# A change to a kernel

A Trainium2 kernel in raw Bass. Each change is traced through the code before it is run; then its result is given, and at the end why.

## The inputs

From the reference program:

~~~python
D_MODEL = 1024
BATCH = 1
SEQ = 1024
DEPTH = 1
BRANCH_WIDTH = D_MODEL // 2
N_BRANCHES = 3
GM_CHUNK = 128
GM_GROUPS = 8
GM_GROUP_DIM = BRANCH_WIDTH // GM_GROUPS
DN_HEADS = 4
DN_HEAD_DIM = BRANCH_WIDTH // DN_HEADS
DN_CHUNK = 64
CONV_WIDTH = 4
SB_HEADS = 8
SB_HEAD_DIM = BRANCH_WIDTH // SB_HEADS
SB_BLOCK = 128
D_FF = 4 * D_MODEL
NORM_EPS = 1e-6
PROJ_SIZES = (BRANCH_WIDTH, BRANCH_WIDTH, BRANCH_WIDTH, BRANCH_WIDTH, BRANCH_WIDTH, BRANCH_WIDTH, DN_HEADS, DN_HEADS, BRANCH_WIDTH, BRANCH_WIDTH, BRANCH_WIDTH, N_BRANCHES * D_MODEL)
P_IN = 9 * BRANCH_WIDTH + 2 * DN_HEADS + N_BRANCHES * D_MODEL
kernel_name = "hybrid_gated_gmlp_deltanet_stickbreaking"
_drawn_inputs = setup_inputs
def setup_inputs(seed: int = 0) -> dict:
    key = jax.random.key(seed)
    ks = jax.random.split(key, 16)
    f32 = jnp.float32
    nrm = lambda k, shp: jax.random.normal(k, shp, f32)
    x = nrm(ks[0], (BATCH, SEQ, D_MODEL))
    norm_g = 1.0 + 0.05 * nrm(ks[1], (DEPTH, 4, D_MODEL))
    w_in = nrm(ks[2], (DEPTH, D_MODEL, P_IN)) * D_MODEL ** -0.5
    b_in = 0.01 * nrm(ks[3], (DEPTH, P_IN))
    sgu_ln_g = 1.0 + 0.05 * nrm(ks[4], (DEPTH, BRANCH_WIDTH))
    sgu_ln_b = 0.01 * nrm(ks[5], (DEPTH, BRANCH_WIDTH))
    w_spatial = nrm(ks[6], (DEPTH, GM_GROUPS, GM_CHUNK, GM_CHUNK)) * GM_CHUNK ** -0.5
    b_spatial = 1.0 + 0.05 * nrm(ks[7], (DEPTH, GM_GROUPS, GM_CHUNK))
    conv_w = nrm(ks[8], (DEPTH, CONV_WIDTH, 3 * BRANCH_WIDTH)) * CONV_WIDTH ** -0.5
    a_log = jnp.log(jax.random.uniform(ks[9], (DEPTH, DN_HEADS), f32, 1.0, 16.0))
    dt = jnp.exp(jax.random.uniform(ks[10], (DEPTH, DN_HEADS), f32, float(np.log(1e-3)), float(np.log(1e-1))))
    dt_bias = dt + jnp.log(-jnp.expm1(-dt))
    dn_norm_g = 1.0 + 0.05 * nrm(ks[11], (DEPTH, DN_HEAD_DIM))
    w_branch = nrm(ks[12], (DEPTH, N_BRANCHES, BRANCH_WIDTH, D_MODEL)) * BRANCH_WIDTH ** -0.5
    w_out = nrm(ks[13], (DEPTH, D_MODEL, D_MODEL)) * D_MODEL ** -0.5
    w_ff1 = nrm(ks[14], (DEPTH, D_MODEL, D_FF)) * D_MODEL ** -0.5
    w_ff2 = nrm(ks[15], (DEPTH, D_FF, D_MODEL)) * D_FF ** -0.5
    return {"x": x, "norm_g": norm_g, "w_in": w_in, "b_in": b_in,
            "sgu_ln_g": sgu_ln_g, "sgu_ln_b": sgu_ln_b, "w_spatial": w_spatial, "b_spatial": b_spatial,
            "conv_w": conv_w, "a_log": a_log, "dt_bias": dt_bias, "dn_norm_g": dn_norm_g,
            "w_branch": w_branch, "w_out": w_out, "w_ff1": w_ff1, "w_ff2": w_ff2}
def setup_inputs(seed=0):
    import zlib
    import numpy as np
    out = dict(_drawn_inputs(seed))
    spreads = {}
    factors = {'b_in': 4.605, 'sgu_ln_g': 4.056, 'sgu_ln_b': 8.0, 'b_spatial': 2.834, 'dn_norm_g': 2.815}
    for name, (base, spread) in spreads.items():
        noise = np.random.default_rng([zlib.crc32(name.encode()), seed]).standard_normal(out[name].shape)
        drawn = base * np.exp(spread * noise) if base else spread * noise
        out[name] = jnp.asarray(drawn.astype(out[name].dtype))
    for name, factor in factors.items():
        out[name] = (out[name] * factor).astype(out[name].dtype)
    return out
~~~

## The kernel

This version passes the check below. Parts that the changes do not touch are left out, as marked.

~~~python
import concourse.bass as bass
from concourse import mybir
from contextlib import ExitStack
import numpy as np
P = 128
D = 1024
S = 1024
KT = D // P
HALF = 512
BW = 512
EPS = 1e-6
NCH = S // P
# ... lines 13 to 31 left out
C_ID, C_UPI, C_UPS, C_LOI, C_LEV = 0, 1, 2, 3, 4
N_LEV = 7
N_CONST = C_LEV + N_LEV
# ... lines 35 to 45 left out
def hybrid_decoder_layer(nc, xT, w_stream, w_bd, w_spT, cols_in, consts_in, outT):
# ... lines 47 to 58 left out
    def sb(name, shape, dt=f32):
        return scope[0].enter_context(nc.sbuf_tensor(name, shape, dt))
    def sem(name):
        return top.enter_context(nc.semaphore(name))
    with top:
        consts = sb("consts", [P, N_CONST, P])
        cols = sb("cols", [P, N_COLS])
        ident = consts[:, C_ID, :]
# ... lines 67 to 69 left out
        up_incl, up_strict, lo_incl = consts[:, C_UPI, :], consts[:, C_UPS, :], consts[:, C_LOI, :]
# ... lines 71 to 73 left out
        act_hi = sb("act_hi", [P, KT, S], f32r)
        act_lo = sb("act_lo", [P, KT, S], f32r)
        bd_g = sb("bd_g", [P, 4, NCH])
# ... lines 77 to 82 stand in the diff
        stage = [sb(f"stage{s}", [P, S]) for s in range(2)]
        rstd0 = sb("rstd0", [P, S])
        scope[0] = ExitStack()
# ... lines 86 to 88 left out
        with scope[0]:
# ... lines 90 to 98 left out
            bd = sb("bd", [P, NCH, 8])
            bt = [sb(f"bt{s}", [P, 4, NCH]) for s in range(5)]
            bd_rows = sb("bd_rows", [4 * NCH, 2, P])
        scope[0] = ExitStack()
        with scope[0]:
# ... lines 104 to 106 left out
            d_gB = sb("d_gB", [P, NCH, P])
            d_bB = sb("d_bB", [P, NCH, P])
            d_eg = sb("d_eg", [P, NCH, P])
            d_dt = sb("d_dt", [P, NCH, P])
            d_at = sb("d_at", [P, NCH, P])
            d_qk = sb("d_qk", [P, NCH, P])
            d_kb = sb("d_kb", [P, NCH, P])
# ... lines 114 to 131 stand in the diff
            a_vT = sb("a_vT", [P, S])
            a_v = sb("a_v", [P, NCH, P])
# ... lines 134 to 144 left out
        with scope[0]:
# ... lines 146 to 148 left out
            g_vt = sb("g_vt", [P, NCH, P])
# ... lines 150 to 205 left out
        z_bank = [bank("z0"), bank("z1")]
        c_bank = bank("cumsum")
        o_bank = bank("attn_out")
        d_bank = [bank("dn0"), bank("dn1")]
        y_bank = [o_bank, c_bank]
        ones_set, cols_loaded = sem("ones_set"), sem("cols_loaded")
        loaded = sem("loaded")
        raw_loaded = [sem(f"raw_loaded{s}") for s in range(2)]
        hi_ready = [sem(f"hi_ready{s}") for s in range(2)]
        lo_ready = [sem(f"lo_ready{s}") for s in range(2)]
# ... lines 216 to 224 left out
        x_ss, x_ln, x_root = sem("x_ss"), sem("x_ln"), sem("x_root")
# ... lines 226 to 231 left out
        dn_zsilu, dn_osq, dn_ks, dn_qs = (sem(n) for n in ("dn_zsilu", "dn_osq", "dn_ks", "dn_qs"))
        dn_prod = [sem(f"dn_prod{g}") for g in range(2)]
# ... lines 234 to 240 stand in the diff
        rows_stored, dn_rows = sem("rows_stored"), sem("dn_rows")
        vT_loaded, at_loaded, at_vt, at_v = sem("vT_loaded"), sem("at_loaded"), sem("at_vt"), sem("at_v")
# ... lines 243 to 291 left out
        def load_weights(sp, n, s, back=0):
# ... lines 293 to 355 left out
        def store_projection(sp, n, s, early=False, shift=0):
# ... lines 357 to 364 left out
        def sp_block(sp, n, s, early=False):
# ... lines 366 to 442 left out
        NBK = len(BLOCKS)
# ... lines 444 to 453 left out
            return s0 + n == P * b + P
        def oldest(x):
# ... lines 456 to 474 stand in the diff
        def o_use(i):
            return dn_use(i, NDS + 2 if i < 3 else NDS)
        SG_SLOTS = [26, 8, 8, 8] + [9.75] * 8
        AT_SLOTS = [0.0, 4.0, 0.0, 6.0]
        for X in range(4 * NBK):
            near = [block_of(v % NBK)[3] / HALF for v in range(X, X + LEAD + 1) if v < 4 * NBK]
            w = 0.8 + 4.0 * sum(near) / len(near)
            first = 0.0 if X % NBK else 1.6
            AT_SLOTS += [first, w - first]
# ... lines 484 to 529 left out
        HALVES, LOADED, NEEDS = {}, {}, {}
# ... lines 531 to 627 left out
        def _(sp):
# ... lines 629 to 698 left out
            def load_rows(h):
                for r, rows in enumerate((d_gB, d_bB)):
                    sp.dma_start(rows[:].rearrange("p n c -> p (n c)"), rowsT[r, h][None, :].broadcast_to([P, S])).then_inc(dn_rows, 16)
# ... lines 702 to 705 left out
            def store_head(h):
                sp.wait_ge(dn_out, 2 * h + 2)
                sp.dma_start(yT[4 + h], d_o).then_inc(dn_yst, 16)
# ... lines 709 to 713 left out
            for i in range(4):
                for b in range(6):
                    n, s = PAIR_DN + 3 * i + b // 2, b % 2
                    load_weights(sp, n + 1, s, back=-dn_shift(n + 1))
                    if b == 4 and i < 3:
                        for g in range(2):
                            sp.wait_ge(dn_taken[g], 1 + dn_use(i, DN_STAGES.index(f"y{N_LEV - 1}")))
# ... lines 721 to 725 left out
                    if b == 0 and i:
                        store_head(i - 1)
# ... lines 728 to 734 stand in the diff
            store_head(3)
            for T in range(2):
# ... lines 737 to 741 left out
            for b in range(7):
# ... lines 743 to 747 left out
                if b == 1:
                    sp.wait_ge(dn_yst, 1 + 64)
# ... lines 750 to 846 left out
            def load_raw(c):
# ... lines 848 to 859 left out
                one = w[0][:, k1] if p in (1, 6, 7) else w[0][:, k2] if p in (2, 3) else w[1][:, k2]
# ... lines 861 to 940 left out
        def _(act):
# ... lines 942 to 1015 left out
            def keep(Y):
# ... lines 1017 to 1020 left out
                nc.scalar.activation(a_keep[Y % 4][:, 0:n], a_b[Y % 4][:, 0:n], ACT.Identity, scale=-1.0, bias=1.0).then_inc(keep_ready, 1)
            def take_turned(Y):
# ... lines 1023 to 1027 left out
                nc.scalar.activation(a_AT[u][X % 2][:, 0:n], d_bank[u][:, 0:n], ACT.Copy).then_inc(at_read, 1)
            for X in range(-LEAD, 4 * NBK + 1):
# ... lines 1030 to 1032 left out
                if X % NBK == 0 and X < 4 * NBK:
                    i = X // NBK
                    for hf in range(2):
                        act.wait_ge(at_vt, 2 * i + hf + 1)
                        act.wait_ge(av_done, 1 + X)
                        nc.scalar.activation(a_v[:, 4 * hf:4 * hf + 4, :], d_bank[hf][:].rearrange("p (n c) -> p n c", c=P),
                                             ACT.Copy).then_inc(at_v, 1)
# ... lines 1040 to 1056 left out
            def inverse_root(out, use, scale, done):
                for g in range(2):
                    act.wait_ge(dn_prod[g], use)
                    nc.scalar.activation(out[:, HALF * g:HALF * g + HALF], d_bank[g][:], ACT.Ln, scale=scale, bias=eps).then_inc(dn_taken[g], 1)
                for g in range(2):
                    act.wait_ge(dn_taken[g], 1 + use)
                nc.scalar.activation(out, out, ACT.Exp, scale=-0.5).then_inc(done, 1)
            def root_of(h, j):
                inverse_root(d_r[j][:], dn_use(h - 1, NDS + j) if h else 1 + j, 1.0, dn_root)
            def decay(h):
                act.wait_ge(dn_min, h + 1)
                nc.scalar.activation(d_dt[:], d_dt[:], ACT.Exp).then_inc(dn_eg, 1)
                if h:
                    act.wait_ge(dn_q, 2 * h)
                nc.scalar.activation(d_eg[:], d_gB[:], ACT.Exp).then_inc(dn_eg, 1)
            def tail(h):
                nc.scalar.activation(d_tail[:], d_tail[:], ACT.Exp).then_inc(dn_eg, 1)
# ... lines 1074 to 1079 stand in the diff
            root_of(0, 1)
            decay(0)
            tail(0)
            beside()
            for i in range(4):
                nxt = i < 3
                for x, name in enumerate(DN_STAGES):
# ... lines 1087 to 1102 stand in the diff
                    if n == 0:
                        act.wait_ge(dn_z, 16 * i + 16)
                        nc.scalar.activation(d_z[:], d_z[:], ACT.Silu).then_inc(dn_zsilu, 1)
# ... lines 1106 to 1114 left out
                    if n == 2:
                        exp_ln_tables()
# ... lines 1117 to 1122 stand in the diff
                nc.scalar.activation(d_kb[:, 4:8, :].rearrange("p n c -> p (n c)"), c_bank[:], ACT.Square).then_inc(dn_osq, 1)
                nc.scalar.activation(d_o[:, HALF:S], c_bank[:], ACT.Copy)
                beside()
                inverse_root(d_wt[:].rearrange("p n c -> p (n c)"), o_use(i), 1.0 / P, dn_oroot)
# ... lines 1127 to 1136 left out
            for hf in range(2):
                act.wait_ge(g_total, 2 + hf + 1)
                nc.scalar.activation(g_rstd[:, HALF * hf:HALF * hf + HALF], d_bank[hf][:], ACT.Ln, scale=1.0 / BW, bias=eps).then_inc(g_ln, 1)
            act.wait_ge(g_ln, 2)
            nc.scalar.activation(g_rstd[:], g_rstd[:], ACT.Exp, scale=-0.5).then_inc(g_root, 1)
            act_beside(act, b8)
            for b in range(4):
                for hf in range(2):
# ... lines 1145 to 1147 left out
                    nc.scalar.activation(g_vt[:, 4 * hf:4 * hf + 4, :], z_bank[hf][:].rearrange("p (n c) -> p n c", c=P), ACT.Copy).then_inc(g_vtr, 1)
# ... lines 1149 to 1157 left out
            for i in range(2):
                for q in range(6):
# ... lines 1160 to 1170 left out
                    if q % 3 == 2:
                        for dd in range(2):
# ... lines 1173 to 1175 left out
                            nc.scalar.activation(tile_of(act_hi, d), m_acc[:, dd, :], ACT.Copy).then_inc(mh_ready, 1)
# ... lines 1177 to 1370 left out
        def _(pe):
# ... lines 1372 to 1374 left out
            def sum0_product(hf):
                t = slice(HALF * hf, HALF * hf + HALF)
                pe.wait_ge(x_sum, 7 * hf + 7)
                nc.tensor.matmul(d_bank[hf][:], ones[:], sum0[:, t], start=True, stop=True).then_inc(x_ss, 1)
            first_banks = (g_bank, z_bank)
            for hf in range(2):
                pe.wait_ge(bank_read[hf], 1)
                t = slice(HALF * hf, HALF * hf + HALF)
                for k in range(KT):
                    for s in range(2):
                        first = hf == 0 and k == 0
# ... lines 1386 to 1415 left out
            for hf in range(2):
                t = slice(HALF * hf, HALF * hf + HALF)
                for k in range(KT):
                    nc.tensor.matmul(z_bank[hf][:], wbd_parts[:, k, :], act_hi[:, k, t], start=(k == 0), stop=False)
                    last = nc.tensor.matmul(z_bank[hf][:], wbd_parts[:, k, :], act_lo[:, k, t], start=False, stop=(k == KT - 1))
# ... lines 1421 to 1424 left out
            for n in range(NCH):
                for part in range(2):
# ... lines 1427 to 1432 stand in the diff
            product_half(pe, N_SB - 1, 1, 0, act_hi, act_lo, 2 * N_SB - 1)
            pe.wait_ge(small, 14)
            for r, t in enumerate((bd_gc, bd_beta)):
                last = nc.tensor.transpose(c_bank[0:4 * NCH, P * r:P * r + P], t[:].rearrange("p h n -> p (h n)"), ident)
# ... lines 1437 to 1441 left out
            def scores(X):
# ... lines 1443 to 1448 left out
                for u in range(2):
                    h = slice(64 * u, 64 * u + 64)
                    nc.tensor.matmul(z_bank[u][:, 0:n], a_q[i % 2][h, P * blk:P * blk + P], a_k[i % 2][h, s0:s0 + n],
# ... lines 1452 to 1459 left out
            def turn(Y):
# ... lines 1461 to 1482 left out
            for X in range(-LEAD, 4 * NBK + 1):
# ... lines 1484 to 1490 left out
                if 0 <= X < 4 * NBK:
                    turn(2 * X)
                    turn(2 * X + 1)
# ... lines 1494 to 1500 left out
            def squares_sum(g, sq, use):
                pe.wait_ge(dn_taken[g], use)
                nc.tensor.matmul(d_bank[g][:], ones[:], sq[:, HALF * g:HALF * g + HALF], start=True, stop=True).then_inc(dn_prod[g], 1)
# ... lines 1504 to 1509 left out
            for i in range(4):
                for x, name in enumerate(DN_STAGES):
                    for g in range(2):
                        pe.wait_ge(dn_taken[g], dn_use(i, x))
                        if name == "gram":
                            pe.wait_ge(dn_ks, i + 1)
                        if name == "qk":
# ... lines 1517 to 1527 stand in the diff
                                last = nc.tensor.matmul(o, chunk(d_x[1], n), chunk(d_x[1], n), start=True, stop=True)
                            elif name == "qk":
                                last = nc.tensor.matmul(o, chunk(d_x[1], n), chunk(d_q, n), start=True, stop=True)
                            elif name == "kT":
# ... lines 1532 to 1546 stand in the diff
                        beside()
                for n in range(NCH):
                    o = (z_bank[1] if n < 4 else c_bank)[:, P * (n % 4):P * (n % 4) + P]
                    if n == 1:
                        pe.wait_ge(dn_q, 2 * i + 2)
                        for g in range(2):
                            pe.wait_ge(dn_taken[g], 1 + dn_use(i, NDS - 1))
# ... lines 1554 to 1556 left out
                    last = nc.tensor.matmul(z_bank[0][:, 0:P], d_TT[:, n, :], d_vb[:, n, :], start=True, stop=(n == 0))
                    if n:
                        last = nc.tensor.matmul(z_bank[0][:, 0:P], d_wt[:, n, :], d_S[:], start=False, stop=True)
# ... lines 1560 to 1563 left out
                    if n < NCH - 1:
                        last = nc.tensor.matmul(z_bank[0][:, P:2 * P], d_kt[:, n, :], d_vn[:], start=True, stop=True)
# ... lines 1566 to 1581 left out
            def channel_sums(of):
                for hf in range(2):
                    nc.tensor.matmul(d_bank[hf][:], ones[:], of[:, HALF * hf:HALF * hf + HALF], start=True, stop=True).then_inc(g_total, 1)
# ... lines 1585 to 1628 left out
            for hf in range(2):
                for b, n, s in half_pass(PAIR_OUT + 4 * hf):
                    first = (hf, b) == (0, 0)
# ... lines 1632 to 1643 left out
            def seventh(m, p):
# ... lines 1645 to 1663 left out
                for k in range(4):
                    one = nc.tensor.matmul(o, hi[:, k0 + k, :], quarter(p, 0)[:, k, :], start=(k == 0 and p in (1, 2, 5)), stop=False, skip_group_check=True)
# ... lines 1666 to 1717 left out
        def _(dve):
            for hf in range(2):
                t = slice(HALF * hf, HALF * hf + HALF)
                for k in range(KT):
# ... lines 1722 to 1725 left out
                    nc.vector.scalar_tensor_tensor(pre_lo[:, k, t], x_sb[:, k, t], cols[:, V_NORM + k:V_NORM + k + 1], pre_hi[:, k, t].bitcast(f32),
                                                   ALU.mult, ALU.subtract).then_inc(x_lo, 1)
                    if (hf, k) == (0, 0):
                        first_lo(dve, 1, 0)
                    if k:
# ... lines 1731 to 1733 left out
                        nc.vector.tensor_tensor(sum0[:, t], sum0[:, t], sq0[c % 2][:], ALU.add).then_inc(x_sum, 1)
            dve.wait_ge(cols_loaded, 16)
            def scale_first(hf, s):
                t = slice(HALF * hf, HALF * hf + HALF)
                if s == 0:
                    dve.wait_ge(x_root, hf + 1)
# ... lines 1740 to 1743 left out
                nc.vector.tensor_tensor(stage[s][:, t], (g_bank if s == 0 else z_bank)[hf][:], rstd0[:, t], ALU.mult).then_inc(bank_read[hf], 1)
# ... lines 1745 to 1750 left out
            nc.vector.tensor_tensor(wbd_parts[:, :, 8:16], wbd[:], wbd_parts[:, :, 0:8].bitcast(f32), ALU.subtract).then_inc(small, 1)
            def normal_lower(k):
                dve.wait_ge(ht_hi, k + 1)
                nc.vector.tensor_tensor(act_lo[:, k, :], h_t[k % 2][:], act_hi[:, k, :].bitcast(f32), ALU.subtract).then_inc(ht_lo, 1)
            def normal_tile(k):
                if k >= 2:
                    dve.wait_ge(ht_lo, k - 1)
                nc.vector.tensor_tensor(h_t[k % 2][:], pre_hi[:, k, :].bitcast(f32), pre_lo[:, k, :].bitcast(f32), ALU.add).then_inc(ht_sum, 1)
# ... lines 1759 to 1761 left out
                nc.vector.tensor_tensor(h_t[k % 2][:], h_t[k % 2][:], rstd0[:], ALU.mult).then_inc(ht_ready, 1)
            dve.wait_ge(x_lo, 2 * KT)
            dve.wait_ge(x_root, 2)
            for n in range(1, N_PRE):
                for s in range(2):
                    for hf in range(2):
# ... lines 1768 to 1772 left out
                        elif (s, hf) == (0, 0):
# ... lines 1774 to 1777 left out
            for hf in range(2):
                dve.wait_ge(bd_mm, hf + 1)
# ... lines 1780 to 1785 stand in the diff
            dve.wait_ge(small, 4)
            nc.vector.tensor_tensor(bt[0][:], bd[:, :, 4:8].rearrange("p n h -> p h n"),
                                    cols[:, V_DTB:V_DTB + 4, None].broadcast_to([P, 4, NCH]), ALU.add).then_inc(small, 1)
            dve.wait_ge(small, 5)
            nc.vector.scalar_tensor_tensor(bt[1][:], bt[0][:], -1.0, bt[0][:], ALU.mult, ALU.min).then_inc(small, 1)
            dve.wait_ge(small, 9)
            nc.vector.scalar_tensor_tensor(bt[0][:], bt[0][:], 0.0, bt[2][:], ALU.max, ALU.add).then_inc(small, 1)
            dve.wait_ge(small, 10)
            nc.vector.scalar_tensor_tensor(bd_g[:], bt[0][:], -1.0, bt[3][:], ALU.mult, ALU.mult).then_inc(small, 1)
            split_lo(dve, N_SB, 0)
            dve.wait_ge(bd_mm, 4)
            nc.vector.tensor_copy(bd_gc[:].rearrange("p h n -> p (h n)"), z_bank[1][:, 0:32]).then_inc(small, 1)
            dve.wait_ge(small, 13)
            nc.vector.tensor_tensor(bd_egc[:], bt[4][:], bd_beta[:], ALU.mult).then_inc(small, 1)
            dve.wait_ge(bd_mm, 5)
            nc.vector.tensor_copy(bd_rows[:], c_bank[0:4 * NCH, 0:2 * P].rearrange("p (r c) -> p r c", c=P)).then_inc(small, 1)
# ... lines 1802 to 1805 left out
            nc.vector.tensor_tensor(a_past[:], lo_incl, ident, ALU.subtract).then_inc(masks_set, 1)
# ... lines 1807 to 1813 left out
            def convolve(h, k):
                j, tap = divmod(k, 4)
                w = cols[:, V_CONV + 16 * j + 4 * h + 3 - tap:V_CONV + 16 * j + 4 * h + 4 - tap]
                if tap == 0:
                    dve.wait_ge(dn_loaded, 48 * h + 48)
                    nc.vector.tensor_scalar(d_x[j][:], d_in[j][:, 3:3 + S], w, None, ALU.mult).then_inc(dn_conv, 1)
                else:
                    dve.wait_ge(dn_conv, 12 * h + k)
                    nc.vector.scalar_tensor_tensor(d_x[j][:], d_in[j][:, 3 - tap:3 - tap + S], w, d_x[j][:],
                                                   ALU.mult, ALU.add).then_inc(dn_conv, 1)
            b = Beside(PAIR_AT, AT_SLOTS, (ACT.Identity,) * 8)
            def product_of_later(Y):
# ... lines 1826 to 1832 left out
                nc.vector.tensor_tensor_scan(run[:, off:off + n][:, ::-1], a_keep[Y % 4][:, 0:n][:, ::-1], floor[:, ::-1],
                                             run[:, off + n:off + n + 1], ALU.mult, ALU.max).then_inc(p_ready, 1)
# ... lines 1835 to 1842 left out
            def mask(Y):
                X, u = divmod(Y, 2)
                i, x = divmod(X, NBK)
                n = block_of(x)[3]
                dve.wait_ge(a_raw, RAWS[NBK] * i + RAWS[x] + u + 1)
                a = a_A[Y % 4][:, n - P:n]
                nc.vector.tensor_tensor(a, a, a_past[:], ALU.mult).then_inc(a_ready, 1)
# ... lines 1850 to 1872 left out
            for j in range(2):
# ... lines 1874 to 1877 left out
                nc.vector.tensor_tensor(d_r[j][:], d_x[j][:], d_x[j][:], ALU.mult).then_inc(dn_sq, 1)
# ... lines 1879 to 1883 left out
            def mask(m, n=4):
                return m[:, None, :].broadcast_to([P, n, P])
            local = [3]
            def chained(ins):
                local[0] += 1
                ins.then_inc(dn_dve, 1)
                dve.wait_ge(dn_dve, local[0])
# ... lines 1891 to 1896 left out
            def scale_k(h):
                dve.wait_ge(dn_root, 2 * h + 2)
                nc.vector.scalar_tensor_tensor(d_x[1][:], d_x[1][:], 1.0, d_r[1][:], ALU.mult, ALU.mult).then_inc(dn_ks, 1)
            def scale_q(h):
                if h:
                    dve.wait_ge(dn_scan_mm, 16 * h)
                nc.vector.scalar_tensor_tensor(d_q[:], d_x[0][:], P ** -0.5, d_r[0][:], ALU.mult, ALU.mult).then_inc(dn_qs, 1)
            def decay_part(h):
                dve.wait_ge(dn_eg, 3 * h + 1)
                chained(nc.vector.tensor_tensor(d_dt[:], d_dt[:], mask(up_incl, NCH), ALU.mult))
            def decay_beta(h):
                chained(nc.vector.tensor_tensor(d_at[:], d_bB[:], d_dt[:], ALU.mult))
            def strict_part(h):
                chained(nc.vector.tensor_tensor(d_at[:], d_at[:], mask(up_strict, NCH), ALU.mult))
                dve.wait_ge(dn_eg, 3 * h + 3)
                chained(nc.vector.tensor_copy(d_last[:], d_eg[:, :, P - 1]))
            def finish_head(h):
                dve.wait_ge(dn_oroot, h + 1)
                nc.vector.scalar_tensor_tensor(d_o, d_o, cols[:, V_DNG:V_DNG + 1], d_wt[:].rearrange("p n c -> p (n c)"),
                                               ALU.mult, ALU.mult).then_inc(dn_out, 1)
                dve.wait_ge(dn_out, 2 * h + 1)
                dve.wait_ge(dn_zsilu, h + 1)
# ... lines 1919 to 1924 stand in the diff
            decay_part(0)
            decay_beta(0)
# ... lines 1927 to 1929 left out
            for i in range(4):
                nxt = i < 3
                for x, name in enumerate(DN_STAGES):
# ... lines 1933 to 1942 stand in the diff
                            nc.vector.tensor_tensor(d_qk[:, c, :], p3, d_dt[:, c, :], ALU.mult).then_inc(dn_taken[g], 1)
                        elif name == "kT":
                            nc.vector.tensor_tensor(d_kb[:, c, :], p3, per_row(bd_egc, i, c), ALU.mult)
# ... lines 1946 to 1962 stand in the diff
                        beside()
                for n in range(NCH):
                    dve.wait_ge(dn_scan_mm, 16 * i + 2 * n + 1)
                    nc.vector.tensor_copy(d_vn[:], z_bank[0][:, 0:P]).then_inc(dn_scan_ev, 1)
                    if n < NCH - 1:
                        dve.wait_ge(dn_scan_mm, 16 * i + 2 * n + 2)
                        if n == 0:
                            nc.vector.tensor_copy(d_S[:], z_bank[0][:, P:2 * P]).then_inc(dn_scan_ev, 1)
                        else:
                            dve.wait_ge(dn_scan_ev, 15 * i + 2 * n)
                            nc.vector.scalar_tensor_tensor(d_S[:], d_S[:], d_last[:, n:n + 1], z_bank[0][:, P:2 * P],
                                                           ALU.mult, ALU.add).then_inc(dn_scan_ev, 1)
# ... lines 1975 to 1995 left out
            nc.vector.tensor_tensor(g_sum[:], g_v[:, 0, :], g_v[:, 1, :], ALU.add).then_inc(g_added, 1)
            dve.wait_ge(g_load[1], 32)
            for b in range(2, 4):
                dve.wait_ge(g_added, b - 1)
                nc.vector.tensor_tensor(g_sum[:], g_sum[:], g_v[:, b, :], ALU.add).then_inc(g_added, 1)
            dve_beside(dve, b8)
            for hf in range(2):
                dve.wait_ge(g_total, hf + 1)
                nc.vector.tensor_scalar(g_mean[:, HALF * hf:HALF * hf + HALF], d_bank[hf][:], 1.0 / BW, None, ALU.mult).then_inc(g_means, 1)
            dve.wait_ge(g_means, 2)
            dve.wait_ge(dn_yst, 1 + 64)
            def less_mean(b):
                nc.vector.tensor_tensor(g_v[:, b, :], g_v[:, b, :], g_mean[:], ALU.subtract).then_inc(g_less, 1)
            def add_squares(b):
# ... lines 2010 to 2012 left out
                nc.vector.tensor_tensor(g_ssq[:], g_sq[0][:] if b == 1 else g_ssq[:], g_sq[b % 2][:], ALU.add).then_inc(g_sqadd, 1)
# ... lines 2014 to 2052 left out
            for i in range(2):
                for q in range(6):
                    n, s = PAIR_BR + 3 * i + q // 2, q % 2
                    for r in range(4):
# ... lines 2057 to 2064 left out
                        first = q % 3 == 0
# ... lines 2066 to 2138 left out
            def weights_sum(m, p):
                one, two = w_raw[0], w_raw[1]
# ... lines 2141 to 2165 left out
            def hidden(m, c):
# ... lines 2167 to 2175 left out
                if c == "21":
                    dve.wait_ge(st_mm, MM[m, 4])
                    whole = z_bank[m % 2][:]
                else:
# ... lines 2180 to 2184 left out
                    whole = f
                nc.vector.scalar_tensor_tensor(f, whole, 0.0, root_x1[:, half_of(int(c[1]) - 1)], ALU.max, ALU.mult).then_inc(st_f, 1)
            def hidden_sum(m, c):
# ... lines 2188 to 2192 left out
                one, two = {"t1": ("12", "11"), "t3": ("22", "12"), "t2": ("22", "t1"), "t4": ("21", "t2")}[c]
# ... lines 2194 to 2217 left out
            def chunk_sum(c):
# ... lines 2219 to 2221 left out
                one = raw_half(HALVES[c][0])
# ... lines 2223 to 2377 left out
        def _(pool):
            nc.gpsimd.memset(ones[:], 1.0).then_inc(ones_set, 1)
            nc.gpsimd.memset(eps, EPS).then_inc(ones_set, 1)
            end_phase(pool, 1)
            end_phase(pool, 2)
            for i in range(4):
                for lev in range(1, N_LEV):
                    for g in range(2):
# ... lines 2386 to 2395 stand in the diff
                            q3 = d_q[:, HALF * g:HALF * g + HALF].rearrange("p (n c) -> p n c", c=P)
                            pool.wait_ge(dn_prod[g], dn_use(i, DN_STAGES.index("qk")))
                            nc.gpsimd.tensor_tensor(q3, q3, d_eg[:, c, :], ALU.mult).then_inc(dn_q, 1)
            end_phase(pool, 3)
            pool.wait_ge(gw_load, 32)
            nc.gpsimd.tensor_tensor(g_w[:], g_w[:], up_incl[:, None, :].broadcast_to([P, 8, P]), ALU.mult).then_inc(g_masked, 1)
def kernel(x, norm_g, w_in, b_in, sgu_ln_g, sgu_ln_b, w_spatial, b_spatial, conv_w, a_log, dt_bias, dn_norm_g,
# ... lines 2403 to 2439 left out
    consts = np.stack([p == c, p <= c, p < c, p >= c, *levels], axis=1).astype(np.float32)
# ... lines 2441 to 2456 left out
~~~

## The check

Each version is built for the chip and then run in the instruction-level simulator with its race detector on. The run must end, and the outputs must be finite and agree with the reference within bounds. A version can fail by a data race, a semaphore race, a deadlock, NaN or inf, wrong values, a read of memory that it has not written, or a refusal by the build. The simulator fills memory that was never written with NaN and refuses most reads of bytes that still belong to an earlier tile.

## Change 1, to the kernel above

~~~diff
--- before.py
+++ after.py
@@ -77,6 +77,9 @@
         bd_beta = sb("bd_beta", [P, 4, NCH])
         bd_gc = sb("bd_gc", [P, 4, NCH])
         bd_egc = sb("bd_egc", [P, 4, NCH])
+        bd_sub = sb("bd_sub", [P, 4, NCH])
+        same_block = [None] + [consts[:, C_LEV + lev - 1, :] for lev in range(1, N_LEV)]
+        below_pair = consts[:, C_LEV + N_LEV - 1, :]
         early = ExitStack()
         early.__enter__()
         scope[0] = early
@@ -114,18 +117,20 @@
             d_kt = sb("d_kt", [P, NCH, P])
             d_vb = sb("d_vb", [P, NCH, P])
             d_TT = sb("d_TT", [P, NCH, P])
-            d_T = sb("d_T", [P, NCH, P])
+            d_out = sb("d_out", [P, NCH, P])
             d_wt = sb("d_wt", [P, NCH, P])
             d_r = [sb(f"d_r{s}", [P, S]) for s in range(2)]
             d_tail = sb("d_tail", [P, NCH])
             d_last = sb("d_last", [P, NCH])
             d_S = sb("d_S", [P, P])
             d_vn = sb("d_vn", [P, P])
-            sb("kept_attention", [P, 1944])
+            d_T = [rstd0[:].rearrange("p (n c) -> p n c", c=P), sb("d_T1", [P, NCH, P])[:]]
+            d_X = sb("d_X", [P, 4, P])
+            sb("kept_attention", [P, 408])
             d_in = [sb(f"d_in{s}", [P, 3 + S]) for s in range(3)]
             d_x.append(sb("d_x2", [P, S]))
-        d_X, d_B = d_gB, d_bB
-        d_o = d_T[:].rearrange("p n c -> p (n c)")
+        d_B = d_bB[:].rearrange("p n c -> p (n c)")
+        d_o = d_out[:].rearrange("p n c -> p (n c)")
         scope[0] = ExitStack()
         with scope[0]:
             a_q, a_k = [sb("a_q0", [P, S])], [sb("a_k0", [P, S])]
@@ -234,7 +239,8 @@
         dn_taken = [sem(f"dn_taken{g}") for g in range(2)]
         dn_dve, dn_out = sem("dn_dve"), sem("dn_out")
         dn_eg, dn_min = sem("dn_eg"), sem("dn_min")
-        dn_tt, dn_b = ([sem(f"{n}{g}") for g in range(2)] for n in ("dn_tt", "dn_b"))
+        dn_x, dn_b = ([sem(f"{n}{g}") for g in range(2)] for n in ("dn_x", "dn_b"))
+        lev_turned, lev_made, LMADE0, dn_sub = ones_set, cols_loaded, 16, x_root
         dn_scan_mm, dn_scan_ev = sem("dn_scan_mm"), sem("dn_scan_ev")
         dn_root, dn_oroot, dn_yst = sem("dn_root"), sem("dn_oroot"), sem("dn_yst")
         dn_z, dn_q = sem("dn_z"), sem("dn_q")
@@ -456,19 +462,33 @@
             return BLOCKS[x][1] == 0
         LAST_OF = [max(x for x in range(NBK) if BLOCKS[x][0] == p) for p in range(len(ORDER))]
         RAWS = [2 * sum(newest(v) for v in range(x)) for x in range(NBK + 1)]
-        DN_STAGES = ["gram", "qk", "kT", "vT", "t0"]
+        DN_STAGES = ["gram", "qk", "kT", "vT"]
         for lev in range(1, N_LEV):
-            DN_STAGES += [f"x{lev}", f"y{lev}"] + ([f"t{lev}"] if lev < N_LEV - 1 else [])
-        DN_STAGES += ["w"]
+            DN_STAGES += [f"x{lev}", f"y{lev}"]
+        DN_STAGES += ["turn", "w"]
         NDS = len(DN_STAGES)
         DN_USES = NDS + 3
-        def low_columns(t, lev):
-            return t.rearrange("p (b two i) -> p b two i", two=2, i=2 ** lev)[:, :, 0, :]
+        def split_columns(t, lev, high):
+            return t.rearrange("p (b two i) -> p b two i", two=2, i=2 ** lev)[:, :, high, :]
+        def halves(lev, g):
+            t = whole(d_T[lev % 2], slice(4 * g, 4 * g + 4))
+            return t[:, 0:256], t[:, 256:512]
+        def next_order(lev, g, high):
+            t = whole(d_T[(lev + 1) % 2], slice(4 * g, 4 * g + 4))
+            if lev == N_LEV - 1:
+                return t.rearrange("p (n two i) -> p n two i", two=2, i=64)[:, :, high, :]
+            return t.rearrange("p (b h two i) -> p h b two i", b=2, two=2, i=2 ** lev)[:, :, :, high, :]
+        def as_next(t, lev):
+            if lev == N_LEV - 1:
+                return t.rearrange("p (n i) -> p n i", i=64)
+            return t.rearrange("p (h b i) -> p h b i", b=2, i=2 ** lev)
+        def high_weights(lev, g):
+            return d_B[:, 512 * (lev % 2) + 256 * g:512 * (lev % 2) + 256 * g + 256]
         def whole(t, c):
             return t[:, c, :].rearrange("p n c -> p (n c)")
         DN_FUNCS = (ACT.Identity, ACT.Gelu, ACT.Identity) * 4
         DN_PRO = [11, 2, 6]
-        DN_HEAD = [2, 3, 1, 2, 1, 2, 1, 5] + [0, 2.72] * (NDS - 5) + [0, 1.5] + [1.2] * (2 * NCH) + [5]
+        DN_HEAD = [2, 3, 1, 2, 1, 2, 1, 5] + [0, 3.2] * (NDS - 5) + [0, 1.5] + [1.5] * (2 * NCH) + [5]
         DN_SLOTS = DN_PRO + DN_HEAD * 4
         def dn_use(i, x):
             return 2 + DN_USES * i + x + 1
@@ -728,7 +748,7 @@
                         load_z(i)
                     if b == 2 and i == 3:
                         for g in range(2):
-                            sp.wait_ge(dn_tt[g], 4)
+                            sp.wait_ge(dn_taken[g], 1 + dn_use(3, DN_STAGES.index("vT")))
                         load_v(0)
             load_weights(sp, PAIR_SG + 1, 0)
             load_v(1)
@@ -1074,6 +1094,7 @@
             for j in range(3):
                 silu(0, j)
             exp_ln_tables()
+            nc.scalar.activation(bd_sub[:], bd_g[:], ACT.Exp).then_inc(dn_sub, 1)
             beside()
             root_of(0, 0)
             beside()
@@ -1087,16 +1108,18 @@
                     for g in range(2):
                         c = slice(4 * g, 4 * g + 4)
                         p3 = d_bank[g][:].rearrange("p (n c) -> p n c", c=P)
-                        if name[0] in "xt" or name == "w":
-                            if name == "t0" and i:
-                                act.wait_ge(dn_yst, 1 + 16 * i)
+                        if name[0] == "x":
+                            lev = int(name[1:])
+                            act.wait_ge(*((dn_taken[g], 1 + dn_use(i, x - 1)) if lev > 1 else (dn_x[g], N_LEV * i + 1)))
+                            nc.scalar.activation(next_order(lev, g, 1), as_next(halves(lev, g)[1], lev), ACT.Copy)
+                        if name[0] == "x" or name in ("turn", "w"):
                             act.wait_ge(dn_prod[g], dn_use(i, x))
-                            dst = d_T if name == "t0" else d_TT if name[0] == "t" else d_wt
-                            if name[0] == "x":
-                                nc.scalar.activation(d_X[:, c, 0:64], d_bank[g][:, 0:256].rearrange("p (n c) -> p n c", c=64),
-                                                     ACT.Copy).then_inc(dn_taken[g], 1)
-                            else:
-                                nc.scalar.activation(dst[:, c, :], p3, ACT.Copy, scale=-1.0 if name == "w" else 1.0).then_inc(dn_taken[g], 1)
+                        if name[0] == "x":
+                            nc.scalar.activation(d_TT[:, 2 * g:2 * g + 2, :], p3[:, 0:2, :], ACT.Copy).then_inc(dn_taken[g], 1)
+                        elif name == "turn":
+                            nc.scalar.activation(d_TT[:, c, :], p3, ACT.Copy).then_inc(dn_taken[g], 1)
+                        elif name == "w":
+                            nc.scalar.activation(d_wt[:, c, :], p3, ACT.Copy, scale=-1.0).then_inc(dn_taken[g], 1)
                         beside()
                 for n in range(NCH):
                     beside()
@@ -1117,6 +1140,8 @@
                     beside()
                     if n == 3:
                         act.wait_ge(dn_scan_mm, 16 * i + 8)
+                        if i:
+                            act.wait_ge(dn_yst, 1 + 16 * i)
                         nc.scalar.activation(d_kb[:, 0:4, :].rearrange("p n c -> p (n c)"), z_bank[1][:], ACT.Square).then_inc(dn_osq, 1)
                         nc.scalar.activation(d_o[:, 0:HALF], z_bank[1][:], ACT.Copy)
                 act.wait_ge(dn_scan_mm, 16 * i + 16)
@@ -1427,6 +1452,10 @@
                     last = nc.tensor.matmul(c_bank[:, 8 * n:8 * n + 8], bdT[:, P * n:P * n + P], ident[0:16, 8 * part:8 * part + 8],
                                             start=(part == 0), stop=(part == 1))
             last.then_inc(bd_mm, 1)
+            for v in range(N_LEV - 1):
+                last = nc.tensor.transpose(z_bank[0][:, P * v:P * v + P] if v < 4 else z_bank[1][:, P * (v - 2):P * (v - 2) + P],
+                                           consts[:, C_LEV + v, :], ident)
+            last.then_inc(lev_turned, 1)
             pe_block(pe, N_SB - 1, 0, act_hi, act_lo, 0)
             pe.wait_ge(small, 11)
             nc.tensor.matmul(z_bank[1][:, 0:32], up_incl, bd_g[:].rearrange("p h n -> p (h n)"), start=True, stop=True).then_inc(bd_mm, 1)
@@ -1517,11 +1546,23 @@
                             pe.wait_ge(dn_qs, i + 1)
                         if name == "vT":
                             pe.wait_ge(dn_silu, 3 * i + 3)
-                        if name == "t0":
-                            pe.wait_ge(dn_tt[g], i + 1)
+                        if name == "x1":
+                            pe.wait_ge(dn_x[g], N_LEV * i + 1)
                         if name[0] == "x":
                             pe.wait_ge(dn_b[g], (N_LEV - 1) * i + int(name[1:]))
-                        for m in range(4):
+                        if name[0] == "y":
+                            pe.wait_ge(dn_x[g], N_LEV * i + 1 + int(name[1:]))
+                        for j in range(2 if name[0] in "xy" else 0):
+                            q, o = 2 * g + j, d_bank[g][:, P * j:P * j + P]
+                            if name[0] == "x":
+                                lev, of = int(name[1:]), slice(P * j, P * j + P)
+                                low, high = halves(lev, g)
+                                nc.tensor.transpose(o, high[:, of], ident)
+                                last = nc.tensor.matmul(d_bank[g][:, 256 + P * j:256 + P * j + P], high_weights(lev, g)[:, of], low[:, of],
+                                                        start=True, stop=True)
+                            else:
+                                last = nc.tensor.matmul(o, d_TT[:, q, :], d_X[:, q, :], start=True, stop=True)
+                        for m in range(0 if name[0] in "xy" else 4):
                             n = 4 * g + m
                             o = d_bank[g][:, P * m:P * m + P]
                             if name == "gram":
@@ -1532,15 +1573,8 @@
                                 last = nc.tensor.transpose(o, chunk(d_x[1], n), ident)
                             elif name == "vT":
                                 last = nc.tensor.transpose(o, chunk(d_x[2], n), ident)
-                            elif name[0] == "t":
-                                last = nc.tensor.transpose(o, (d_TT if name == "t0" else d_T)[:, n, :], ident)
-                            elif name[0] == "x":
-                                last = nc.tensor.matmul(d_bank[g][:, 64 * m:64 * m + 64], d_B[:, n, :], low_columns(d_T[:, n, :], int(name[1:])),
-                                                        start=True, stop=True)
-                            elif name == f"y{N_LEV - 1}":
-                                last = nc.tensor.matmul(d_bank[g][0:64, 64 * m:64 * m + 64], d_X[:, n, 0:64], d_TT[:, n, 64:P], start=True, stop=True)
-                            elif name[0] == "y":
-                                last = nc.tensor.matmul(d_bank[g][:, 64 * m:64 * m + 64], d_TT[:, n, :], d_X[:, n, 0:64], start=True, stop=True)
+                            elif name == "turn":
+                                last = nc.tensor.transpose(o, d_T[N_LEV % 2][:, n, :], ident)
                             else:
                                 last = nc.tensor.matmul(o, d_kb[:, n, :], d_TT[:, n, :], start=True, stop=True)
                         last.then_inc(dn_prod[g], 1)
@@ -1780,6 +1814,14 @@
                 nc.vector.tensor_copy(bdT[:, HALF * hf:HALF * hf + HALF], z_bank[hf][0:16, :]).then_inc(bdT_ready, 1)
             for s in range(2):
                 split_lo(dve, N_SB - 1, s)
+            dve.wait_ge(lev_turned, 3)
+            nc.vector.tensor_scalar(below_pair, z_bank[0][:, 0:P], -1.0, None, ALU.mult).then_inc(lev_made, 1)
+            for v, o, turned_at in ((0, 4, z_bank[0][:, 0:4 * P]), (4, 2, z_bank[1][:, 2 * P:4 * P])):
+                t = consts[:, C_LEV + v:C_LEV + v + o, :]
+                nc.vector.tensor_tensor(t, t, turned_at.rearrange("p (n c) -> p n c", c=P), ALU.add).then_inc(lev_made, 1)
+            for lev in range(1, N_LEV):
+                dve.wait_ge(lev_made, LMADE0 + 2 + lev)
+                nc.vector.tensor_tensor(same_block[lev], same_block[lev], same_block[lev - 1] if lev > 1 else ident, ALU.add).then_inc(lev_made, 1)
             dve.wait_ge(bd_mm, 3)
             nc.vector.tensor_tensor(bd[:], c_bank[:, 0:64].rearrange("p (n c) -> p n c", c=8),
                                     cols[:, None, V_BBD:V_BBD + 8].broadcast_to([P, NCH, 8]), ALU.add).then_inc(small, 1)
@@ -1919,6 +1961,8 @@
                 nc.vector.tensor_tensor(d_o, d_o, d_z[:], ALU.mult).then_inc(dn_out, 1)
             differences(0)
             limited(0)
+            dve.wait_ge(dn_sub, 3)
+            chained(nc.vector.tensor_tensor(bd_sub[:], bd_sub[:], bd_beta[:], ALU.mult))
             beside()
             beside()
             scale_k(0)
@@ -1933,10 +1977,21 @@
                     for g in range(2):
                         c = slice(4 * g, 4 * g + 4)
                         p3 = d_bank[g][:].rearrange("p (n c) -> p n c", c=P)
-                        if name in ("gram", "qk", "kT", "vT") or name[0] == "y":
+                        if name in ("gram", "qk", "kT", "vT") or name[0] in "xy":
                             dve.wait_ge(dn_prod[g], dn_use(i, x))
                         if name == "gram":
+                            for m in range(4):
+                                n = 4 * g + m
+                                nc.vector.scalar_tensor_tensor(d_TT[:, n, :], p3[:, m, :], bd_sub[:, i, n:n + 1], below_pair, ALU.mult, ALU.mult)
                             nc.vector.tensor_tensor(d_at[:, c, :], p3, d_at[:, c, :], ALU.mult).then_inc(dn_taken[g], 1)
+                            dve.wait_ge(dn_taken[g], 1 + dn_use(i, x))
+                            first, below = whole(d_T[1], c), whole(d_TT, c)
+                            for r in range(2):
+                                out = first[:, 256 * r:256 * r + 256].rearrange("p (m h i) -> p m h i", m=4, i=2)
+                                part = below.rearrange("p (m h b i) -> p b m h i", m=4, b=2, i=2)[:, r]
+                                one = ident.rearrange("p (h b i) -> p b h i", b=2, i=2)[:, r, None].broadcast_to([P, 4, 32, 2])
+                                last = nc.vector.tensor_tensor(out, part, one, ALU.add)
+                            last.then_inc(dn_x[g], 1)
                             if g and i:
                                 finish_head(i - 1)
                         elif name == "qk":
@@ -1946,17 +2001,12 @@
                             nc.vector.tensor_tensor(d_kt[:, c, :], p3, d_tail[:, c, None].broadcast_to([P, 4, P]), ALU.mult).then_inc(dn_taken[g], 1)
                         elif name == "vT":
                             nc.vector.tensor_tensor(d_vb[:, c, :], p3, per_row(bd_beta, i, c), ALU.mult).then_inc(dn_taken[g], 1)
-                            dve.wait_ge(dn_taken[g], 1 + dn_use(i, 0))
-                            chained(nc.vector.tensor_tensor(d_TT[:, c, :], d_at[:, c, :], mask(consts[:, C_LEV, :]), ALU.mult))
-                            nc.vector.scalar_tensor_tensor(d_TT[:, c, :], d_TT[:, c, :], -1.0, mask(ident), ALU.mult, ALU.add).then_inc(dn_tt[g], 1)
+                        if name[0] == "x":
+                            nc.vector.tensor_tensor(d_X[:, 2 * g:2 * g + 2, :], p3[:, 2:4, :], mask(same_block[int(name[1:])], 2), ALU.mult).then_inc(dn_x[g], 1)
                         if name[0] == "y":
                             lev = int(name[1:])
-                            if lev == N_LEV - 1:
-                                o = d_TT[0:64, c, 64:P]
-                                nc.vector.tensor_tensor(o, o, d_bank[g][0:64, 0:256].rearrange("p (n c) -> p n c", c=64), ALU.subtract).then_inc(dn_taken[g], 1)
-                            else:
-                                o = low_columns(whole(d_T, c), lev)
-                                nc.vector.tensor_tensor(o, o, d_bank[g][:, 0:256].rearrange("p (q i) -> p q i", i=2 ** lev), ALU.subtract).then_inc(dn_taken[g], 1)
+                            nc.vector.tensor_tensor(next_order(lev, g, 0), as_next(halves(lev, g)[0], lev), as_next(d_bank[g][:, 0:256], lev),
+                                                    ALU.subtract).then_inc(dn_taken[g], 1)
                             if g and nxt:
                                 for k in range(2):
                                     convolve(i + 1, 2 * int(name[1:]) - 2 + k)
@@ -2386,10 +2436,10 @@
                         c = slice(4 * g, 4 * g + 4)
                         if lev == 1:
                             pool.wait_ge(dn_taken[g], 1 + dn_use(i, DN_STAGES.index("gram")))
-                        else:
-                            pool.wait_ge(dn_prod[g], dn_use(i, DN_STAGES.index(f"x{lev - 1}")))
-                        nc.gpsimd.tensor_tensor(d_B[:, c, :], d_at[:, c, :], consts[:, None, C_LEV + lev, :].broadcast_to([P, 4, P]),
-                                                ALU.mult).then_inc(dn_b[g], 1)
+                        elif lev > 2:
+                            pool.wait_ge(dn_prod[g], dn_use(i, DN_STAGES.index(f"x{lev - 2}")))
+                        nc.gpsimd.tensor_copy(high_weights(lev, g).rearrange("p (b i) -> p b i", i=2 ** lev),
+                                              split_columns(whole(d_at, c), lev, 1)).then_inc(dn_b[g], 1)
                     if lev == 1:
                         for g in range(2):
                             c = slice(4 * g, 4 * g + 4)
~~~

### Trace

1. Hunks in order.
 - SBUF: adds `bd_sub`, and the views `same_block` and `below_pair` over `consts`. `d_T` becomes `rstd0` plus `d_T1`. `d_X` gets its own tile, `d_B` is flat `d_bB`, `d_o` moves to `d_out`, and the pad shrinks.
 - Semaphores: `dn_tt` becomes `dn_x`; `ones_set`, `cols_loaded` and `x_root` are reused.
 - Stages: the `t` stages go, `turn` arrives; layout helpers and slot weights change.
 - SP: the `load_v(0)` wait changes.
 - ACT: exp into `bd_sub`, high-half copies, `turn`, and a moved `dn_yst` wait.
 - PE: mask transposes and new x/y products.
 - DVE: mask building, the first inverse, masking into `d_X`, and the y update.
 - Pool: a copy of high columns replaces a masked multiply.

2. Space. The old pad is 1944*4 = 7776 bytes. The new parts are 4096 (`d_T1`) + 2048 (`d_X`) + 1632 (pad) = 7776, so `d_in` keeps its offset. `d_out` replaces `d_T` at 4096. Only `bd_sub` adds 128 bytes.

3. Mask transposes. v=0..3 go to `z_bank[0]` columns 0..511, and v=4,5 to `z_bank[1]` columns 256..511. Earlier readers were the `bdT` copies, and the `bdT` transposes printed just above need their output. DVE waits for `lev_turned` 3 before reading. The next PE write of `z_bank[1]` waits for `small` 11, which DVE's later work feeds. No overlap.

4. Can reused counters be met by the wrong increment? `ones_set` holds 2 from Pool, and PE adds the third after the normalisation that used `ones` and `eps`. `cols_loaded` is 16; DVE itself waited for 16, then makes 17, 18, 19. The loop waits for 16+2+lev: 19 at lev 1, 20 at lev 2, 24 at lev 6, each equal to the count so far. `x_root` is 2 from ACT and `dn_sub` 3 also comes from ACT. Counts agree.

5. Mask values. `below_pair` (slot 6) is minus the transposed level 0. Slots 0..5 become symmetric by adding their transposes. Then `same_block[1]` = level 0 + identity, blocks of 2; `same_block[2]` blocks of 4; `same_block[6]` blocks of 64. Slot 6 is outside the range added to, so it is not spoiled.

6. First inverse. `d_at` is strictly upper, with beta on the column. The lower pair entry needs beta of its row and exp(g) of its row, because adjacent cumulative sums differ by one g. `bd_sub[:, i, n:n+1]` is exp(`bd_g`)*`bd_beta` by partition, chained after `dn_sub` 3. The identity plus the negative pair is right. Views: 4*32*2*2 = 512, and each half is 4*32*2 = 256 columns. The STT writes of `d_TT` precede the `d_at` multiply whose `dn_taken` increment DVE waits for.

7. Layout at a middle trip, lev 2. `halves` holds blocks of 4, 64 per half. `as_next` numbers block k = 2h+b. `next_order` puts it at b*256 + 8h + 4*high, so even merged blocks land in the low half and odd ones in the high half. For lev 6, 4 blocks of 64 per half go to `(n two i)`, natural order, in `d_T[7%2]` = `d_T[1]`, which `turn` reads. `split_columns` gives Pool's high columns in the same natural order, 256 per g.

8. Product. x: `high_weights^T @ low` is A's high rows times low columns, 128 by 128. The mask keeps equal block numbers and drops mixed chunks. `d_TT[q]` is high transposed, so y gives high @ X, and low minus that is the block inverse. Values agree.

9. Counts. `dn_x[g]` gains 1 at gram and 6 at x1..x6, that is 7 = N_LEV per head. PE y1 of head 0 waits for 2, y6 for 7, x1 of head 1 for 8. `dn_taken[g]` gains one per stage: DVE in the first four and y, ACT in x, turn and w. `dn_b` gains 6 per head, as waited. NDS is 4+12+2 = 18, and DN_HEAD has 8 + 26 + 2 + 16 + 1 entries, covering 18*2 stages. `convolve` indices 0..11 come from levels 1..6.

10. Buffer reuse. ACT's high copy at lev writes the `d_T` half that x(lev-1) read, after y(lev-1) was taken. Its missing increment is followed by ACT's `dn_taken`, and the Trainium skill's PSUM page calls the ScalarE queue strict FIFO. For x1, `dn_x` 7i+1 follows all of head i-1's y6. `turn` g=0 overwrites `d_TT` chunks 2,3 that y6 g=1 reads; PE ran y6 g=1 before turn g=0, and matmuls complete in order. Gram of head i overwrites `d_TT` after the scan matmuls of i-1, since `dn_prod` follows them on PE.

11. Pool buffers. lev 3 rewrites buffer 1 after x1's product, lev 6 buffer 0 after x4's. lev 2 of a head follows Pool's wait for gram taken. Row loads for the next head wait for y6, printed unchanged. `decay_beta` is done before gram, so `d_bB` is free.

12. `d_o`: ACT writes it at n=3 after `dn_yst` 1+16i, when stores of heads 0..i-1 have landed. SP's store of i-1 needs `dn_out` 2i, raised in `finish_head` at gram i, before that wait. No cycle.

13. `load_v(0)` now waits for vT taken in head 3, equal in reach to the old `dn_tt` for `d_x2` and `d_in`. Could `g_v` reach into the old pad, now `d_T1`? The deciding allocation lines are left out. `rstd0` being free during this phase likewise rests on unseen lines; its printed uses are all in the first normalisation.

14. PSUM sharing. In x, after one `dn_prod`, ACT reads `p3[:, 0:2, :]` and DVE reads `p3[:, 2:4, :]` of the same `d_bank[g]`. Nothing orders these reads. The PSUM page says two engines on one bank and quadrant collide on silicon, reads included. The check describes a race detector in a simulator, and two reads conflict on no bytes; whether it raises this is not shown. PE's overwrite in y waits for both `dn_taken` and `dn_x`, so read against write is closed.

15. Operands: each DVE op has at most one PSUM input, Pool touches SBUF only, and the views have at most three free dims.

16. Weighing: arithmetic, counts and reuse close. The riskiest access is the double read of `d_bank[g]`; its overwrite is closed by `pe.wait_ge(dn_x[g], N_LEV * i + 1 + int(name[1:]))`. The unordered read pair would be a bank conflict if the detector counts reads, and the aliasing of step 13 is the second risk. A pass is forecast, with the bank conflict as the main alternative.

Verdict before the run: it passes the check (chance of passing: 66 in 100).

### Result

The version failed with a data race.

~~~text
PsumBankConflict: PSUM bank conflict (core 0): Activation READ(dn0) and the earlier DVE READ(dn0) both use PSUM bank 6, partitions 0-31, and nothing orders them: the earlier instruction is DVE instruction #469 and engine Activation is only synchronized with DVE instructions through #466.
Prior Instruction I-16054 : DVE TensorTensor wait:S[dn_prod0]>=7 out=[dt.float32@d_X_set:[[512, 128], [1, 256]]] in=[dt.float32@dn0_set+256:[[512, 128], [1, 256]], dt.float32@consts_set+512:[[1408, 128], [0, 2], [1, 128]]] op=AluOpType.mult  update:S[dn_x0]++1
Current Instruction I-2963 : ACT Activation wait:S[dn_prod0]>=7 out=[dt.float32@d_TT_set:[[1024, 128], [1, 256]]] in=[dt.float32@dn0_set:[[512, 128], [1, 256]], 0, 1, 0] func=ActivationFunctionType.Copy  update:S[dn_taken0]++1
  Fi
~~~

## Trying a fix

Step 14 named this pair: at `x1` of head 0 (`dn_prod0` at 7) DVE's read of `dn0` into `d_X` and ACT's into `d_TT` share bank 6, unordered. ACT must wait for `dn_x[g]`, DVE's increment on that read; every `x` level and group shares the line.

~~~diff
--- before.py
+++ after.py
@@ -1116,4 +1116,5 @@
                             act.wait_ge(dn_prod[g], dn_use(i, x))
                         if name[0] == "x":
+                            act.wait_ge(dn_x[g], N_LEV * i + 1 + int(name[1:]))
                             nc.scalar.activation(d_TT[:, 2 * g:2 * g + 2, :], p3[:, 0:2, :], ACT.Copy).then_inc(dn_taken[g], 1)
                         elif name == "turn":
~~~

ACT's count is the one PE awaits before `y`: 2 at `x1` of head 0, 7 at `x6`, 9 at `x1` of head 1. DVE's masking read needs only `dn_prod[g]`, not ACT's read, so no direct cycle appears. The left-out `beside()` work might still close one, and heads and levels after the stop have not been checked. Counts and buffer reuse traced closed, so a pass is likelier. Chance of passing: 77 in 100.

The patched version passed the check.

The pass confirms that ordering ACT's read behind DVE's closes the fault at all x levels and heads, and that no cycle through the left-out `beside()` work, which the forecast could only suspect, stops the run; the version was not run on a chip. The patch cures the fault. DVE could instead wait for `dn_taken[g]` at `1 + dn_use(i, x)` before its read; that order was not run.

## Why change 1 failed

The rule is in the Trainium skill's page on PSUM: two engines may not be in one bank and 32-partition quadrant together, reads included, however disjoint their columns. Before the change, ACT alone read the bank in x stages and DVE alone in y stages.

A chip would be harmed if the reads overlap, which nothing prevents, since one semaphore value releases both: that page measured `PSUM_COLLISION` and mostly wrong data. This kernel on a chip: not run.

The trace in hindsight. Step 14 reached the exact pair and then failed to count it. It wrote "two reads conflict on no bytes; whether it raises this is not shown". The check as printed names a data race and does not mention bank conflicts, but the step itself cites the page whose rule goes by bank and quadrant. Having found "Nothing orders these reads", it had a certain breach.

The waits it cites order PE's overwrite after both readers and do not order the readers against each other. Step 16 repeats this by naming `pe.wait_ge(dn_x[g], N_LEV * i + 1 + int(name[1:]))` as the closing line. The same count was what ACT lacked.

The space sum, stage numbers and semaphore counts in steps 2, 4 and 9 recount correctly. The allocations behind the aliasing risk of step 13 are unchanged in the patched version, which passed.

To carry over. When a change lets two engines access one PSUM bank in the same 32-partition quadrant, look for an order between those two accesses themselves, reads included; disjoint columns and a guarded overwrite by a third engine do not supply it.
